# Transformer block with two-part attention and a top-4 mixture of experts

A Trainium2 kernel in raw Bass, and a series of changes to it. Each change is traced through the code, then its result is given.

The kernel runs one block on 256 tokens: the tensor engine projects, scores and mixes attention heads in eight PSUM banks, while the vector and scalar engines keep, bias and exponentiate what those banks hold. In the expert part the vector engine builds one-hot matrices, with which the tensor engine gathers up to 64 tokens for each of two experts into `xg`, through PSUM. The sync queue streams expert weights into `gu_ring` and `dn_ring`, and a runtime loop, with the last pair after it, handles 16 expert pairs per round, with more rounds when an expert has more than 64 tokens. Each expert half runs `gate_up`, the activation, `down` and `combine`, which adds into sums begun by `begin_sum`. Every engine has its own instruction stream, and named semaphores with counted waits order all sharing of banks, rings and SBUF buffers.

## The inputs

The reference program's inputs, by name, type and shape:

~~~text
x: float32 [1, 256, 1024]
attn_norm_w: float32 [1, 1024]
w_in: float32 [1, 1024, 3072]
diff_lambda_q1: float32 [1, 32]
diff_lambda_k1: float32 [1, 32]
diff_lambda_q2: float32 [1, 32]
diff_lambda_k2: float32 [1, 32]
diff_subln_w: float32 [1, 64]
w_out: float32 [1, 1024, 1024]
ffn_norm_w: float32 [1, 1024]
router_w: float32 [1, 1024, 32]
router_b: float32 [1, 32]
w_gate_up: float32 [1, 32, 1024, 2048]
b_gate_up: float32 [1, 32, 2048]
w_down: float32 [1, 32, 1024, 1024]
b_down: float32 [1, 32, 1024]
final_norm_w: float32 [1024]
~~~

## The kernel

This version passes the check below. Parts that the changes do not touch are left out, as marked.

~~~python
import numpy as np
import concourse.bass as bass
from concourse import mybir
from concourse.alu_op_type import AluOpType as ALU
from contextlib import ExitStack
F32 = mybir.dt.float32
I32 = mybir.dt.int32
U32 = mybir.dt.uint32
BF16 = mybir.dt.bfloat16
ACT = mybir.ActivationFunctionType
AX = mybir.AxisListType
P = 128
T, D = 256, 1024
TT = T // P
KT = D // P
HD = 64
NH = 8
DK = HD // 2
EPS = 1e-5
LAM_INIT = 0.8 - 0.6
NE, TOPK, FF = 32, 4, 1024
LIMIT, ALPHA = 7.0, 1.702
CAP = 64
PAIRS = NE // 2
ROUNDS = T // CAP
SLOPES = [2.0 ** (-8.0 * (i + 1) / (2 * NH)) for i in range(2 * NH)]
FAR = 1e30
WS = 2048
GUN, DNN = 8, 2
LAST = 5
def moe_block(nc, x, attn_norm_w, w_in, lq1, lk1, lq2, lk2, subln_w, w_out, ffn_norm_w, router_w, router_b,
              w_gate_up, b_gate_up, w_down, b_down, final_norm_w, out):
    ctx = ExitStack()
    with ctx:
        def sb(name, shape, dt=F32):
            return ctx.enter_context(nc.sbuf_tensor(name, shape, dt))
        def sem(name):
            return ctx.enter_context(nc.semaphore(name))
# ... lines 39 to 55 left out
        NB = 2 * FF + D
        dn_flat = dn_ring[:, :, :].rearrange("p s c -> p (s c)")
        bias_rows, bias_rest = dn_flat[:, 0:NB], dn_flat[:, 2 * WS:2 * WS + NB]
        def part(a, n):
            return shared[:, a:a + n]
# ... lines 61 to 101 left out
        psum = ctx.enter_context(nc.psum_tensor("psum", [P, 8, 512], F32))
# ... lines 103 to 175 left out
        gather_done = sem("gather_done")
        xg_ready = sem("xg_ready")
        gu_used = sem("gu_used")
        dn_used = sem("dn_used")
        sig_ready = sem("sig_ready")
        act_ready = sem("act_ready")
        bias_sel_ready = sem("bias_sel_ready")
        selT_done = sem("selT_done")
        combT_ready = sem("combT_ready")
        actT_done = sem("actT_done")
        actT_ready = sem("actT_ready")
        yrow_ready = sem("yrow_ready")
        dve_loop = sem("dve_loop")
        bias_used = sem("bias_used")
        sig_top = sem("sig_top")
        acc_done = sem("acc_done")
        tok = "b (a p) d -> p (b a) d"
        TURN_AT = {4: 0, 6: 1, 8: 2, 10: 3, 11: 4, 13: 5, 15: 6}
        DQK, DV, EQ, EK, EV = range(5)
        FILL = {0: [(DV, k) for k in range(4, KT)], 1: [(EQ, 2), (EQ, 3)], 2: [(EQ, 4), (EQ, 5), (EQ, 6)],
                3: [(EQ, 7), (EK, 0), (EK, 1)], 4: [(EK, 2), (EK, 3), (EK, 4)], 5: [(EK, 5), (EK, 6), (EK, 7)],
                6: [(EV, 0), (EV, 1)], 7: [(EV, 2), (EV, 3), (EV, 4)], 8: [(EV, 5), (EV, 6), (EV, 7)]}
        OUT = {9: [(0, 1), (0, 0)], 10: [(1, 0)], 11: [(2, 0)], 12: [(3, 0)], 13: [(1, 1)], 14: [(4, 0)], 15: [(5, 0)]}
        block = ctx.enter_context(nc.Block())
        @block.sync
        def _(sp):
            xv = x.rearrange(tok, p=P)
            sp.dma_start(xres[:, 0, :], xv[:, 0, :]).then_inc(x_in[0], 16)
            w_in_v = w_in.rearrange("o (k p) c -> p (o k) c", p=P)
            for k in range(2):
                sp.dma_start(gu_ring[:, 0, D * k:D * (k + 1)], w_in_v[:, k, 0:D]).then_inc(w_in_first[k], 16)
            for g in range(3):
                if g == 1:
                    for q in range(3):
                        rows = bias_rows[NE * q:NE * (q + 1), :]
                        sp.dma_start(rows[:, 0:2 * FF], b_gate_up[0, :, :]).then_inc(bias_in, 16)
                        sp.dma_start(rows[:, 2 * FF:NB], b_down[0, :, :]).then_inc(bias_in, 16)
                    for i, v in enumerate((lq1, lk1, lq2, lk2)):
                        sp.dma_start(lam_rows[:, i, :], v.broadcast_to([P, DK])).then_inc(small_in, 16)
                    sp.dma_start(rb[:, :], router_b.broadcast_to([P, NE])).then_inc(small_in, 16)
                for q in range(g == 0, 4):
                    s = 4 * g + q
                    sp.dma_start(gu_ring[:, s, :].rearrange("p (k c) -> p k c", k=2),
                                 w_in_v[:, 2 * q:2 * q + 2, D * g:D * (g + 1)]).then_inc(w_in_in[s], 16)
            w_out_v = w_out.rearrange("o (k p) c -> p (o k) c", p=P)
            gu_v = w_gate_up[0, :, :, :].rearrange("e (q p j) c -> p e q (j c)", p=P, j=2)
            dn_v = w_down[0, :, :, :].rearrange("e (q p k) c -> p e q (k c)", p=P, k=4)
            def load_gu(e, half, q):
                s = 4 * half + q
                sp.dma_start(gu_ring[:, 2 * s:2 * s + 2, :].rearrange("p (e j) c -> p e (j c)", e=1),
                             gu_v[:, bass.ds(e, 1), q, :]).then_inc(gu_in[s], 16)
            def load_dn(e, q):
                sp.dma_start(dn_ring[:, 2 * q:2 * q + 2, :].rearrange("p (e j) c -> p e (j c)", e=1),
                             dn_v[:, bass.ds(e, 1), q, :]).then_inc(dn_in[q], 16)
            for s in range(GUN):
                if s == 2:
                    sp.wait_ge(bias_split, 1)
                    for q in range(4):
                        sp.dma_start(dn_ring[:, q, :].rearrange("p (k c) -> p k c", k=2),
                                     w_out_v[:, 2 * q:2 * q + 2, :]).then_inc(w_out_in[q], 16)
                if s < 6:
                    sp.wait_ge((dqk_used, eq_used, ev_used)[s // 2], 2 * (s % 2) + 2)
                elif s == 6:
                    sp.wait_ge(ev_used, 4)
                    sp.wait_ge(scores_done, NH)
                else:
                    sp.wait_ge(scores_done, 2 * NH)
                    sp.wait_ge(pv_done, 2 * NH)
                load_gu(s // 4, s // 4, s % 4)
            sp.wait_ge(w_out_used, 8)
            load_dn(0, 0)
            sp.wait_ge(x1_done, 2 * TT)
            load_dn(0, 1)
            sp.wait_ge(rounds_ready, 1)
            more = sp.value_load(more_rounds[0:1, 0:1], min_val=0, max_val=ROUNDS - 1)
            def load_gu_half(j, e, half, chunks=range(4)):
                for q in chunks:
                    sp.wait_ge(gu_used, j * GUN + (4 * half + q + 1))
                    load_gu(e + half, half, q)
            def load_dn_first(j, e):
                for q in range(DNN):
                    sp.wait_ge(dn_used, j * (2 * DNN) + (DNN + q + 1))
                    load_dn(e, q)
            def load_dn_second(j, e):
                for q in range(DNN):
                    sp.wait_ge(dn_used, j * (2 * DNN) + (q + 1))
                    load_dn(e, q)
            with sp.Fori(0, more * PAIRS + (PAIRS - LAST)) as j:
# ... lines 264 to 279 left out
            load_dn_second(more * PAIRS + (PAIRS - 1), NE - 1)
            sp.wait_ge(gu_used, more * (PAIRS * GUN) + PAIRS * GUN)
            sp.dma_start(gu_ring[:, 0, 0:D], final_norm_w.rearrange("(a d) -> a d", a=1).broadcast_to([P, D]))\
                .then_inc(fw_in, 16)
            out_v = out.rearrange(tok, p=P)
            for a in range(TT):
                for c in range(2):
                    sp.wait_ge(h_ready, 2 * a + c + 1)
                    sp.dma_start(out_v[:, a, 512 * c:512 * (c + 1)], hmix[:, a, 512 * c:512 * (c + 1)])\
                        .then_inc(out_done, 16)
            sp.wait_ge(out_done, 16 * 2 * TT)
        @block.gpsimd
        def _(pool):
            count = [0]
            def link(ins):
                count[0] += 1
                ins.then_inc(pool_step, 1)
                pool.wait_ge(pool_step, count[0])
            def eye(m):
                link(nc.gpsimd.memset(m, 0.0))
                return nc.gpsimd.affine_select(out=m, in_=m, compare_op=ALU.not_equal, fill=1.0, base=0,
                                               pattern=[[-1, P]], channel_multiplier=1)
            eye(ident[:, :]).then_inc(tables, 1)
            nc.gpsimd.memset(ones_f, 1.0).then_inc(ones_made, 1)
            for dst in (dist_diff, dist_int):
                nc.gpsimd.iota(dst[:, T:T + P], pattern=[[-1, P]], base=0, channel_multiplier=1,
                               allow_small_or_imprecise_dtypes=True).then_inc(tables, 1)
                nc.gpsimd.iota(dst[:, 0:T], pattern=[[-1, T]], base=P, channel_multiplier=1,
                               allow_small_or_imprecise_dtypes=True).then_inc(tables, 1)
            nc.gpsimd.iota(iota[:, :], pattern=[[1, CAP]], base=0, channel_multiplier=0,
                           allow_small_or_imprecise_dtypes=True).then_inc(tables, 1)
            def rsqrt(n, src, dst):
                pool.wait_ge(ms_ready, n)
                nc.gpsimd.tensor_tensor(dst, src, st[:, 62:63].broadcast_to(list(dst.shape)), ALU.pow)\
                    .then_inc(rs_ready, 1)
            pool.wait_ge(consts, 1)
            rsqrt(1, st[:, 0:2], st[:, 2:4])
            for i in range(NH // 2):
                rsqrt(2 + i, st[:, 16:20], st[:, 20:24])
            pool.wait_ge(probs_ready, 2 * NH)
            link(nc.gpsimd.memset(ones, 1.0))
            nc.gpsimd.affine_select(out=tri, in_=ones, compare_op=ALU.is_gt, fill=0.0, base=0,
                                    pattern=[[1, P]], channel_multiplier=-1).then_inc(tri_made, 1)
            for a in range(TT):
                rsqrt(2 + NH // 2 + a, st[:, a:a + 1], st[:, 2 + a:3 + a])
            pool.wait_ge(logitsT_done, 1)
            nc.gpsimd.memset(yrow, 0.0).then_inc(yrow_ready, 1)
            nc.gpsimd.memset(combT, 0.0).then_inc(combT_ready, 1)
            for a in range(TT):
                rsqrt(4 + NH // 2 + a, st[:, a:a + 1], st[:, 2 + a:3 + a])
        @block.scalar
        def _(act):
            act.dma_start(xres[:, 1, :], x.rearrange(tok, p=P)[:, 1, :]).then_inc(x_in[1], 16)
            act.dma_start(prm_rows[0:8, :], attn_norm_w.rearrange("o (k p) -> (o k) p", p=P)).then_inc(prm_in, 16)
            act.dma_start(prm_rows[8:16, :], ffn_norm_w.rearrange("o (k p) -> (o k) p", p=P)).then_inc(prm_in, 16)
            for i in range(2):
                act.dma_start(prm[HD * i:HD * (i + 1), 16:17], subln_w.rearrange("o d -> d o")).then_inc(sub_in, 16)
            def squares(a):
                return nc.scalar.activation(hmix[:, a, :], xres[:, a, :], ACT.Square, accum_out=st[:, a:a + 1])
            act.wait_ge(consts, 1)
            nc.scalar.activation(st[:, 60:61], st[:, 62:63], ACT.Exp)
            act.wait_ge(prm_ready, 1)
            for b, turned in ((0, KT + 2), (2, KT + 6)):
                if b == 2:
                    for a in range(TT):
                        act.wait_ge(x_in[a], 16)
                        last = squares(a)
                    last.then_inc(sq_done, 1)
# ... lines 348 to 353 left out
            def keep_v(done, n, b0, c0):
                act.wait_ge(done, n)
                act.wait_ge(rs_ready, 1)
                for a in range(TT):
                    last = nc.scalar.activation(vS[:, a, c0:c0 + 512], bank[b0 + a][:, :], ACT.Copy,
                                                scale=st[:, 2 + a:3 + a])
                last.then_inc(v_ready, 1)
            def exps(g):
                act.wait_ge(max_ready, g + 1)
                s = scores[g % 2]
                lo, z = 24 + 4 * (g % 2), 32 + 4 * (g % 2)
                maps = 2 if g < NH else 1
                for c, w, i in ((0, T, 2), (T, P, 0)):
                    for m in range(maps):
                        acc = {"accum_out": st[:, z + i + m:z + i + m + 1]} if g < NH else {}
                        last = nc.scalar.activation(s[:, m, c:c + w], s[:, m, c:c + w], ACT.Exp,
                                                    bias=st[:, lo + i + m:lo + i + m + 1], scale=-1.0, **acc)
                last.then_inc(exp_done, 1)
            def turn_probs(g):
                act.wait_ge(probsT_done, g + 1)
                if g >= 1:
                    act.wait_ge(pv_done, g)
                nc.scalar.activation(probsT, bank[6][:, 0:384], ACT.Copy).then_inc(probsT_ready, 1)
# ... lines 377 to 387 left out
            def keep_mixT(kt):
                act.wait_ge(mixT_done, kt + 1)
                if kt == 0:
                    act.wait_ge(sub_ready, 1)
                scale = prm[:, 16:17] if kt < NH // 2 else 1.0
                nc.scalar.activation(mixT[:, kt, :], bank[7][:, P:P + T], ACT.Copy, scale=scale)\
                    .then_inc(mixT_ready, 1)
            exps(0)
            for g in range(2 * NH + 1):
# ... lines 397 to 410 left out
                if g == NH:
                    act.wait_ge(scores_read, NH)
                    act.dma_start(rw, router_w.rearrange("o (k p) e -> p (o k) e", p=P)).then_inc(rw_in, 16)
                    act.dma_start(ffn_p[:, :].rearrange("p (q j) -> p q j", j=2),
# ... lines 415 to 433 left out
            nc.scalar.activation(st[:, 61:62], st[:, 61:62], ACT.Sigmoid, scale=ALPHA).then_inc(sig_top, 1)
            def expert(j, half, last=False):
                def nth(m, c):
                    return j * (2 * m) + (m * half + c)
                def keep_y():
                    act.wait_ge(dn_used, nth(DNN, DNN))
                    nc.scalar.activation(yrow, bank[4][:, :], ACT.Copy).then_inc(yrow_ready, 1)
                def keep_comb():
                    act.wait_ge(selT_done, nth(1, 1))
                    nc.scalar.activation(combT, bank[7][:, 0:T], ACT.Copy).then_inc(combT_ready, 1)
                act.wait_ge(gu_used, nth(4, 4))
                nc.scalar.activation(sig_t, bank[2][:, :], ACT.Sigmoid, scale=ALPHA).then_inc(sig_ready, 1)
                act.wait_ge(actT_done, nth(1, 1))
                nc.scalar.activation(actT, bank[7][:, :], ACT.Copy).then_inc(actT_ready, 1)
                if last:
                    keep_comb()
                    keep_y()
                else:
                    keep_y()
                    keep_comb()
# ... lines 454 to 464 left out
        def _(pe):
            mm = nc.tensor.matmul
            def turn(dst, src, rows=P):
                return nc.tensor.transpose(dst, src, ident[0:rows, 0:rows])
            pe.wait_ge(tables, 1)
            def turn_x(a, k):
                c = T * (k % 2) + P * a
                turn(bank[4 + k // 2][:, c:c + P], xres[:, a, P * k:P * (k + 1)]).then_inc(hT_done, 1)
            def project(chunk, k):
                g = (0, 1, 1, 2, 2)[chunk]
                s = 4 * g + k // 2
                base = D * (k % 2)
                w = gu_ring[:, s, base:base + D]
                if s == 0:
                    pe.wait_ge(w_in_first[k], 16)
                elif chunk in (DQK, DV, EK) and k % 2 == 0:
                    pe.wait_ge(w_in_in[s], 16)
                if chunk in (DQK, EQ, EK):
                    b0, m0, n = {DQK: (0, 0, 8), EQ: (0, 4, 4), EK: (2, 0, 4)}[chunk]
                    for m in range(n):
                        b, c = b0 + m // 2, T * (m % 2)
                        last = mm(bank[b][:, c:c + T], w[:, P * (m0 + m):P * (m0 + m + 1)], hT[:, k, :],
                                  start=(k == 0 and m % 2 == 0), stop=(k == KT - 1), skip_group_check=True)
                else:
                    b0, v0 = {DV: (6, 0), EV: (0, 512)}[chunk]
                    for a in range(TT):
                        last = mm(bank[b0 + a][:, :], hT[:, k, P * a:P * (a + 1)], w[:, v0:v0 + 512],
                                  start=(k == 0), stop=(k == KT - 1))
                if chunk in (DQK, EQ, EV) and k % 2:
                    last.then_inc({DQK: dqk_used, EQ: eq_used, EV: ev_used}[chunk], 1)
                if chunk == DV and k == KT - 1:
                    last.then_inc(dv_done, 1)
                if chunk == EK and k == KT - 1:
                    last.then_inc(ek_done, 1)
            pe.wait_ge(x_in[0], 16)
            for k in range(KT):
                turn_x(0, k)
            pe.wait_ge(prm_in, 16 * 2)
            turn(bank[0][:, 0:16], prm_rows, 16).then_inc(prmT_done, 1)
            pe.wait_ge(x_in[1], 16)
            for k in range(4):
                turn_x(1, k)
            for k in range(KT):
# ... lines 508 to 516 left out
                if k in (0, 1, 4, 5):
                    pe.wait_ge(hT_ready_a, (1, 2, 0, 0, 3, 4)[k])
                elif k % 2 == 0:
                    pe.wait_ge(hT_ready_v, (0, 0, 1, 0, 0, 0, 2)[k])
                project(DQK, k)
            def score(g):
                if g in (0, 4, NH):
                    pe.wait_ge(qk_ready, {0: 2, 4: 4, NH: 8}[g])
                if g >= 1:
                    pe.wait_ge(scores_read, g)
                h = g % NH
                maps = 2 if g < NH else 1
                rows = HD // maps
                for m in range(maps):
                    r0 = HD * (h % 2) + rows * m
                    tq, tk = (h // 2, 4 + h // 2) if g < NH else (8 + h // 2, 12 + h // 2)
                    q, k = qkT[r0:r0 + rows, tq, :], qkT[r0:r0 + rows, tk, :]
                    mm(bank[4 + m][:, 0:T], q[:, P:T], k, start=True, stop=True)
                    last = mm(bank[4 + m][:, T:T + P], q[:, 0:P], k[:, 0:P], start=True, stop=True)
                last.then_inc(scores_done, 1)
            def turn_probs(g):
                pe.wait_ge(probs_ready, g + 1)
                if g == 0:
                    pe.wait_ge(v_ready, 1)
                if g >= 1:
                    pe.wait_ge(probsT_ready, g)
                for b in range(3):
                    last = turn(bank[6][:, P * b:P * (b + 1)], probs[g % 2][:, P * b:P * (b + 1)])
                last.then_inc(probsT_done, 1)
            def pv(g):
                pe.wait_ge(probsT_ready, g + 1)
                if g >= 1:
                    pe.wait_ge(pv_read, g)
# ... lines 550 to 557 left out
                mm(bank[7][:, HD:P], pt[:, 0:P], v[:, 0, :], start=True, stop=False)
                mm(bank[7][:, HD:P], pt[:, P:T], v[:, 1, :], start=False, stop=True).then_inc(pv_done, 1)
            def turn_mix(kt, g):
                if kt < NH // 2:
                    pe.wait_ge(mix_ready, kt + 1)
                pe.wait_ge(pv_read, g - 1)
                if kt >= 1:
                    pe.wait_ge(mixT_ready, kt)
                for a in range(TT):
                    last = turn(bank[7][:, P + P * a:2 * P + P * a], hmix[:, a, P * kt:P * (kt + 1)])
                last.then_inc(mixT_done, 1)
            def out_half(kt, a, c):
                pe.wait_ge(mixT_ready, kt + 1)
                if kt == 0 and a == 1:
                    pe.wait_ge(qk_ready, 8)
                if kt == 0 and a == 0:
                    pe.wait_ge(v_ready, 2)
# ... lines 575 to 582 left out
            def out_project(kt, a):
                for c in range(2):
                    out_half(kt, a, c)
            project(DV, 0)
            project(DV, 1)
            score(0)
            project(DV, 2)
            project(DV, 3)
            for g in range(2 * NH):
                if g == 1:
                    pe.wait_ge(qk_ready, 3)
                    project(EQ, 0)
                    project(EQ, 1)
                if g >= 1:
                    turn_probs(g - 1)
                if g + 1 < 2 * NH:
                    score(g + 1)
                for i, (chunk, k) in enumerate(FILL.get(g, ())):
                    if k == 0:
                        pe.wait_ge(qk_ready, {EK: 4, EV: 6}[chunk])
                    project(chunk, k)
                    if i == 0 and g in TURN_AT:
                        turn_mix(TURN_AT[g], g)
                if g in TURN_AT and TURN_AT[g] >= NH // 2:
                    turn_mix(TURN_AT[g], g)
                for i, (kt, a) in enumerate(OUT.get(g, ())):
                    out_project(kt, a)
                    if i == 0 and g in TURN_AT and TURN_AT[g] < NH // 2:
                        turn_mix(TURN_AT[g], g)
                if g >= 1:
                    pv(g - 1)
            def turn_x1(a, k):
                pe.wait_ge(x1_ready, 2 * a + 1 + k // 4)
                b, c = ((4 + k // 4, P * (k % 4)) if a == 0 else (6, P * k) if k < 4 else (7, P * (k - 4)) if k < 6
                        else (5, P * (k - 6)))
                turn(bank[b][:, c:c + P], xres[:, a, P * k:P * (k + 1)]).then_inc(x1T_done, 1)
            def router_logits(a):
                for k in range(KT):
# ... lines 621 to 631 left out
            def turn_logits(a):
                pe.wait_ge(logitsT_ready, a + 1)
                turn(bank[2 * a + 1][:, 0:P], logitsT[:, P * a:P * (a + 1)]).then_inc(logits_done, 1)
            def begin_sum(a, c):
                return mm(bank[(0, 5)[a] + c][:, :], ident[:, :], xres[:, a, 512 * c:512 * (c + 1)], start=True,
                          stop=True, skip_group_check=True)
            def count_before(dst, parts):
                for i, (m, a) in enumerate(parts):
                    for k in range(TOPK):
                        last = mm(dst, m, sel_k[:, a, k, :], start=(i == 0 and k == 0),
                                  stop=(i == len(parts) - 1 and k == TOPK - 1))
                return last
# ... lines 644 to 659 left out
            out_project(7, 1)
            pe.wait_ge(tri_made, 1)
            pe.wait_ge(chosen_ready, 1)
            count_before(bank[4][:, 0:NE], [(tri, 0)]).then_inc(pos_done, 1)
            for k in range(KT):
                turn_x1(1, k)
            router_logits(1)
            turn_logits(1)
            begin_sum(0, 0)
            begin_sum(0, 1).then_inc(bias_used, 1)
            pe.wait_ge(chosen_ready, 2)
            count_before(bank[4][:, NE:2 * NE], [(ones, 0), (tri, 1)]).then_inc(pos_done, 1)
            begin_sum(1, 0)
            def gather(v):
                pe.wait_ge(sel_ready, v)
                for k in range(KT):
                    b, c = 2 + k // 4, P * (k % 4)
                    for a in range(TT):
                        rows = xres[:, a, :].rearrange("t (q p j) -> t q j p", p=P, j=2)[:, k // 2, k % 2, :]
                        last = mm(bank[b][:, c:c + P], rows, sel[:, a, :, :].rearrange("p e n -> p (e n)"),
                                  start=(a == 0), stop=(a == TT - 1))
                    if k % 4 == 3:
                        last.then_inc(gather_done, 1)
            def turn_sel(v):
                pe.wait_ge(selg_ready, v)
                for a in range(TT):
                    last = turn(bank[7][:, P * a:P * (a + 1)], selg[:, a, :, :].rearrange("p e n -> p (e n)"))
                last.then_inc(selT_done, 1)
            def combine(v):
                pe.wait_ge(yrow_ready, v)
                pe.wait_ge(combT_ready, v)
                for a in range(TT):
                    for c in range(2):
                        rows = slice(CAP * c, CAP * (c + 1))
                        last = mm(bank[(0, 5)[a] + c][:, :], combT[rows, P * a:P * (a + 1)], yrow[rows, :], start=False,
                                  stop=True, skip_group_check=True)
                    yield last
            def add_bias(b, c, col, half):
                return mm(bank[b][CAP * c:CAP * (c + 1), :], bias_sel[half][0:3 * NE, :], bias3[0:3 * NE, col:col + 512],
                          start=True, stop=False, skip_group_check=True)
            def gate_up_bias(v, half, gathered=None):
                pe.wait_ge(bias_sel_ready, v)
                for b in range(2):
                    if gathered is not None:
                        pe.wait_ge(xg_ready, gathered * 2 + (b - 1))
                    for c in range(2):
                        add_bias(2 + b, c, FF * b + 512 * c, half)
            def gate_up(j, half):
                for k in range(KT):
                    s = 4 * half + k // 2
                    if k % 2 == 0:
                        pe.wait_ge(gu_in[s], j * 16 + 16)
                    for b in range(2):
                        for c in range(2):
                            w0 = FF * b + 512 * c
                            last = mm(bank[2 + b][CAP * c:CAP * (c + 1), :], xg[:, k, CAP * half:CAP * (half + 1)],
                                      gu_ring[:, 8 * half + k, w0:w0 + 512], start=False, stop=(k == KT - 1),
                                      skip_group_check=True)
                    if k % 2:
                        last.then_inc(gu_used, 1)
            def down(j, half):
                for k in range(KT):
                    q = k // 4
                    if k % 4 == 0:
                        pe.wait_ge(dn_in[q], j * 32 + 16 * (half + 1))
                    a0 = P * (k % 4) + CAP * (k // 4)
                    for c in range(2):
                        w0 = D * (k % 2) + 512 * c
                        last = mm(bank[4][CAP * c:CAP * (c + 1), :], actT[:, a0:a0 + CAP],
                                  dn_ring[:, k // 2, w0:w0 + 512], start=False, stop=(k == KT - 1),
                                  skip_group_check=True)
                    if k % 4 == 3:
                        last.then_inc(dn_used, 1)
            def expert(j, half, last_one=False):
                def nth(m, c):
                    return j * (2 * m) + (m * half + c)
                gate_up(j, half)
                list(combine(nth(1, 1)))
                for c in range(2):
                    last = add_bias(4, c, 2 * FF + 512 * c, half)
                last.then_inc(bias_used, 1)
                pe.wait_ge(act_ready, nth(1, 1))
                for c in range(4):
                    last = turn(bank[7][:, P * c:P * (c + 1)], act_t.rearrange("n (p k) -> n k p", k=4)[:, c, :])
                last.then_inc(actT_done, 1)
                if half == 0:
                    gate_up_bias(nth(1, 2), 1)
                elif not last_one:
                    gather(j + 2)
                pe.wait_ge(actT_ready, nth(1, 1))
                if last_one:
                    turn_sel(nth(1, 1))
                    down(j, half)
                    return
                down(j, half)
                turn_sel(nth(1, 1))
                if half == 1:
                    gate_up_bias(nth(1, 2), 0, j + 2)
            gather(1)
            begin_sum(1, 1)
            count_before(bank[4][:, 2 * NE:3 * NE], [(ones, 0), (ones, 1)]).then_inc(counts_done, 1)
            pe.wait_ge(rounds_ready, 1)
            more = pe.value_load(more_rounds[0:1, 0:1], min_val=0, max_val=ROUNDS - 1)
            gate_up_bias(1, 0, 1)
            with pe.Fori(0, more * PAIRS + (PAIRS - 1)) as j:
                expert(j, 0)
                expert(j, 1)
            expert(more * PAIRS + (PAIRS - 1), 0)
            expert(more * PAIRS + (PAIRS - 1), 1, last_one=True)
            for last in combine(more * (2 * PAIRS) + (2 * PAIRS + 1)):
                last.then_inc(acc_done, 1)
        @block.vector
        def _(dve):
            V = nc.vector
            count = [0]
            def link(ins):
                count[0] += 1
                ins.then_inc(dve_step, 1)
                dve.wait_ge(dve_step, count[0])
            dve.wait_ge(tables, 6)
            V.memset(st[:, 62:63], -0.5).then_inc(consts, 1)
# ... lines 781 to 790 left out
            def mean_square(rs_count, sums, value):
                dve.wait_ge(sums, value)
                V.tensor_scalar(st[:, 0:2], st[:, 0:2], 1.0 / D, EPS, ALU.mult, ALU.add).then_inc(ms_ready, 1)
                dve.wait_ge(rs_ready, rs_count)
# ... lines 795 to 808 left out
            def keep_qk(t0, b, scale):
                V.scalar_tensor_tensor(out=qkT[:, t0:t0 + 2, :], in0=bank[b][:, :].rearrange("p (m t) -> p m t", m=2),
                                       scalar=scale, in1=rs_row.unsqueeze(1).broadcast_to([P, 2, T]), op0=ALU.mult,
                                       op1=ALU.mult).then_inc(qk_ready, 1)
            def rest_of_bias(n):
                rows = slice(NE * (2 - n), 2 * NE)
                link(V.tensor_tensor(bias_rest[rows, :], (bias_rows if n == 2 else bias_rest)[rows, :], bias3[rows, :],
                                     ALU.subtract))
            def bias_part(n):
                rows = slice(NE * (2 - n), 2 * NE)
                return V.tensor_copy(bias3[rows, :], bias_rest[rows, :])
# ... lines 820 to 834 left out
            def negated_scores(g):
                dve.wait_ge(scores_done, g + 1)
                slope = SLOPES[2 * (g % NH) + (g >= NH)]
                dist = dist_diff if g < NH else dist_dil
                maps = 2 if g < NH else 1
                s = scores[g % 2]
                V.scalar_tensor_tensor(out=s[:, 0:maps, :], in0=dist.unsqueeze(1).broadcast_to([P, maps, T + P]),
                                       scalar=slope, in1=psum[:, 4:4 + maps, 0:T + P], op0=ALU.mult,
                                       op1=ALU.subtract).then_inc(scores_read, 1)
                dve.wait_ge(scores_read, g + 1)
                for c, w, i in ((0, T, 2), (T, P, 0)):
                    lo = 24 + 4 * (g % 2) + i
# ... lines 847 to 871 left out
            def norm_pair(kt):
                dve.wait_ge(pv_read, 2 * kt + 2)
                hv = hmix[:, :, P * kt:P * (kt + 1)]
                sq = posm[:, :, 0:P]
                link(V.tensor_tensor(sq, hv, hv, ALU.mult))
                link(V.tensor_reduce(st[:, 12:16].rearrange("p (a h) -> p a h", a=TT),
                                     sq.rearrange("p a (h d) -> p a h d", d=HD), AX.X, ALU.add))
                V.tensor_scalar(st[:, 16:20], st[:, 12:16], 1.0 / HD, EPS, ALU.mult, ALU.add).then_inc(ms_ready, 1)
                dve.wait_ge(rs_ready, 2 + kt)
                hv4 = hv.rearrange("p a (h d) -> p a h d", d=HD)
                rs = st[:, 20:24].rearrange("p (a h) -> p a h", a=TT).unsqueeze(3).broadcast_to([P, TT, 2, HD])
                V.tensor_tensor(hv4, hv4, rs, ALU.mult).then_inc(mix_ready, 1)
# ... lines 884 to 893 left out
            for g in range(2 * NH):
# ... lines 895 to 904 left out
                if g == NH - 2:
                    dve.wait_ge(ek_done, 1)
                    for h in range(2):
                        keep_qk(12 + 2 * h, 2 + h, 1.0)
                if g >= 3 and g % 2 == 1 and g <= NH + 1:
                    norm_pair((g - 3) // 2)
                if g == 4:
                    dve.wait_ge(eq_used, 4)
                    for h in range(2):
                        keep_qk(8 + 2 * h, h, HD ** -0.5)
            dve.wait_ge(rw_in, 16)
            V.tensor_tensor(rw, rw, prm[:, 8:16].unsqueeze(2).broadcast_to([P, KT, NE]), ALU.mult).then_inc(rw_ready, 1)
            link(V.tensor_copy(iota_e, iota[:, 0:NE]))
            link(V.memset(posm[:, :, :], -1.0))
            link(V.tensor_reduce(expert_of[:, 0:NE], ident[:, 0:3 * NE].rearrange("p (q e) -> p e q", q=3), AX.X, ALU.add))
            link(V.tensor_copy(expert_of[:, NE:NE + 1], expert_of[:, 0:1]))
            def add_x1(a):
                for c in range(2):
                    dve.wait_ge(x1_done, 2 * a + c + 1)
                    xs = xres[:, a, 512 * c:512 * (c + 1)]
                    V.tensor_tensor(xs, xs, bank[2 * a + c][:, :], ALU.add).then_inc(x1_ready, 1)
            def keep_x1T(a, turned, b, k0, n):
                dve.wait_ge(x1T_done, turned)
                V.tensor_copy(x1T[a][:, k0:k0 + n, :].rearrange("p k t -> p (k t)"), bank[b][:, 0:P * n])\
                    .then_inc(x1T_ready_v, 1)
            def mean_of(a):
                dve.wait_ge(sq_done, 2 + a)
                V.tensor_scalar(st[:, a:a + 1], st[:, a:a + 1], 1.0 / D, EPS, ALU.mult, ALU.add).then_inc(ms_ready, 1)
            def keep_logits(a):
                dve.wait_ge(logitsT_done, a + 1)
                V.tensor_copy(logitsT[:, P * a:P * (a + 1)], bank[2 * a][:, 0:P]).then_inc(logitsT_ready, 1)
            wide = [P, TOPK, NE]
            def choose_experts(a):
                dve.wait_ge(logits_done, a + 1)
                link(V.tensor_reduce(logits[:, a, :], bank[2 * a + 1][:, 0:P].rearrange("p (s e) -> p e s", s=4), AX.X,
                                     ALU.add))
                dve.wait_ge(rs_ready, 2 + NH // 2 + a)
# ... lines 942 to 952 left out
            def positions(a):
                dve.wait_ge(pos_done, a + 1)
                link(V.scalar_tensor_tensor(out=slot0[:, a, :], in0=bank[4][:, NE * a:NE * (a + 1)], scalar=1.0,
                                            in1=chosen[:, a, :], op0=ALU.add, op1=ALU.mult))
                link(V.tensor_scalar(posm[:, a, 2:2 + NE], slot0[:, a, :], 1.0, None, ALU.subtract))
            def first_sel(a):
                link(V.tensor_tensor(sel[:, a, :, :], posm[:, a, 2:4].unsqueeze(2).broadcast_to([P, 2, CAP]),
                                     iota[:, :].unsqueeze(1).broadcast_to([P, 2, CAP]), ALU.is_equal))
                flat = sel[:, a, :, :].rearrange("p e n -> p (e n)")
                return V.tensor_scalar(flat, flat, st[:, 2 + a:3 + a], None, ALU.mult)
# ... lines 963 to 980 left out
            link(V.tensor_tensor(top_e[:, :, 0:TOPK], top_e[:, :, 0:TOPK],
                                 st[:, 52:54].unsqueeze(2).broadcast_to([P, TT, TOPK]), ALU.mult))
            link(V.tensor_tensor(selg_k, sel_k, top_e[:, :, 0:TOPK].unsqueeze(3).broadcast_to(wide2), ALU.mult))
            link(V.tensor_reduce(gates[:, :, 0:NE], selg_k.rearrange("p a k e -> p a e k"), AX.X, ALU.add))
            link(V.tensor_copy(gates[:, :, NE:NE + 1], gates[:, :, 0:1]))
            four = [P, TT, 2, CAP]
            def one_hot(dst, c, n):
                return V.tensor_tensor(dst, posm[:, :, bass.ds(c, n)].unsqueeze(3).broadcast_to(four),
                                       iota[:, :].unsqueeze(1).unsqueeze(1).broadcast_to(four), ALU.is_equal)
            def choose(pos_c, gate_c, chain):
                chain(one_hot(selg, pos_c, 1))
                V.tensor_tensor(selg, selg, gates[:, :, bass.ds(gate_c, 1)].unsqueeze(3).broadcast_to(four),
                                ALU.mult).then_inc(selg_ready, 1)
            def choose_bias(e, half):
                V.tensor_copy(bias_sel[half][0:3 * NE, :],
                              expert_of[0:3 * NE, bass.ds(e, 1)].broadcast_to([3 * NE, CAP])).then_inc(bias_sel_ready, 1)
            def keep_xg(v):
                for b in range(2):
                    dve.wait_ge(gather_done, v * 2 + (b - 1))
                    V.tensor_tensor(xg[:, 4 * b:4 * b + 4, :], bank[2 + b][:, :].rearrange("p (k n) -> p k n", k=4),
                                    ffn_p[:, 4 * b:4 * b + 4].unsqueeze(2).broadcast_to([P, 4, P]), ALU.mult)\
                        .then_inc(xg_ready, 1)
            for r in range(1, ROUNDS):
                link(V.tensor_scalar(posm[:, :, 2 + NE * r:2 + NE * (r + 1)], slot0, 1.0 + CAP * r, None, ALU.subtract))
            choose_bias(0, 0)
            dve.wait_ge(ffn_in, 16)
            keep_xg(1)
            dve.wait_ge(counts_done, 1)
            link(V.reduce_max(st[:, 54:55], bank[4][:, 2 * NE:3 * NE], AX.X))
            link(V.tensor_scalar(st[:, 55:56], st[:, 54:55], float(CAP), 1.0, ALU.is_gt, ALU.add))
            for r in range(2, ROUNDS):
                link(V.scalar_tensor_tensor(out=st[:, 55:56], in0=st[:, 54:55], scalar=float(CAP * r), in1=st[:, 55:56],
                                            op0=ALU.is_gt, op1=ALU.add))
            V.tensor_scalar(more_rounds[:, :], st[:, 55:56], 1.0, None, ALU.subtract).then_inc(rounds_ready, 1)
            choose(2, 0, link)
            dve.wait_ge(sig_top, 1)
            dve.wait_ge(rounds_ready, 1)
            more = dve.value_load(more_rounds[0:1, 0:1], min_val=0, max_val=ROUNDS - 1)
            STEPS = 7
            def expert(j, half, chain, last=False, last_pair=False):
                def nth(m, c):
                    return j * (2 * m) + (m * half + c)
                i = j % PAIRS
                if not last:
                    dve.wait_ge(bias_used, nth(1, 1))
                    choose_bias(i * 2 + (half + 1), 1 - half)
                if half == 0 and not last_pair:
                    dve.wait_ge(gather_done, j * 2 + 2)
                    chain(one_hot(sel, j * 2 + 4, 2))
                    flat = sel[:, :, :, :].rearrange("p a e n -> p a (e n)")
                    V.tensor_tensor(flat, flat, st[:, 2:4].unsqueeze(2).broadcast_to([P, TT, P]), ALU.mult)\
                        .then_inc(sel_ready, 1)
                dve.wait_ge(gu_used, nth(4, 4))
                chain(V.tensor_scalar(up_t, bank[3][:, :], 1.0 - LIMIT, 1.0 + LIMIT, ALU.max, ALU.min))
                dve.wait_ge(sig_ready, nth(1, 1))
                chain(V.scalar_tensor_tensor(out=up_t, in0=bank[2][:, :], scalar=LIMIT, in1=up_t, op0=ALU.min,
                                             op1=ALU.mult))
                V.scalar_tensor_tensor(out=act_t, in0=sig_t, scalar=st[:, 61:62], in1=up_t, op0=ALU.min,
                                       op1=ALU.mult).then_inc(act_ready, 1)
                if last:
                    return
                if half == 1:
                    keep_xg(j + 2)
                dve.wait_ge(selT_done, nth(1, 1))
                choose(j * 2 + (half + 3), i * 2 + (half + 1), chain)
            def pair(j, last_pair=False):
                at = [0]
                def chain(ins):
                    at[0] += 1
                    ins.then_inc(dve_loop, 1)
                    dve.wait_ge(dve_loop, j * STEPS + at[0])
                expert(j, 0, chain, last_pair=last_pair)
                expert(j, 1, chain, last=last_pair, last_pair=last_pair)
# ... lines 1054 to 1065 left out
_INS = ['x', 'attn_norm_w', 'w_in', 'diff_lambda_q1', 'diff_lambda_k1', 'diff_lambda_q2', 'diff_lambda_k2',
        'diff_subln_w', 'w_out', 'ffn_norm_w', 'router_w', 'router_b', 'w_gate_up', 'b_gate_up', 'w_down', 'b_down',
        'final_norm_w']
def kernel(**inputs):
# ... lines 1070 to 1073 left out
    for name in _INS:
        a = np.ascontiguousarray(inputs[name])
        arrays[f"in_{name}_dram"] = a
        args.append(nc.dram_tensor(f"in_{name}_dram", a.shape, mybir.dt.from_np(a.dtype), kind="ExternalInput").ap())
    out = nc.dram_tensor("out_0_dram", (1, T, D), F32, kind="ExternalOutput").ap()
# ... lines 1079 to 1082 left out
~~~

## The check

Each version is built for the chip and then run in the instruction-level simulator with its race detector on. The run must end, and the outputs must be finite and agree with the reference within bounds. A version can fail by a data race (a PSUM bank conflict among them), a semaphore race, a deadlock, NaN or inf, wrong values, a read of memory that it has not written, or a refusal by the build. The simulator fills memory that was never written with NaN and refuses most reads of bytes that still belong to an earlier tile.

## Change 1, to the kernel above

~~~diff
--- before.py
+++ after.py
@@ -190,6 +190,7 @@
         sig_top = sem("sig_top")
         acc_done = sem("acc_done")
         tok = "b (a p) d -> p (b a) d"
+        XG_BANKS = ((2, 3), (7, 6))
         TURN_AT = {4: 0, 6: 1, 8: 2, 10: 3, 11: 4, 13: 5, 15: 6}
         DQK, DV, EQ, EK, EV = range(5)
         FILL = {0: [(DV, k) for k in range(4, KT)], 1: [(EQ, 2), (EQ, 3)], 2: [(EQ, 4), (EQ, 5), (EQ, 6)],
@@ -669,11 +670,11 @@
             begin_sum(0, 1).then_inc(bias_used, 1)
             pe.wait_ge(chosen_ready, 2)
             count_before(bank[4][:, NE:2 * NE], [(ones, 0), (tri, 1)]).then_inc(pos_done, 1)
-            begin_sum(1, 0)
-            def gather(v):
+            count_before(bank[4][:, 2 * NE:3 * NE], [(ones, 0), (ones, 1)]).then_inc(counts_done, 1)
+            def gather(v, first=False):
                 pe.wait_ge(sel_ready, v)
                 for k in range(KT):
-                    b, c = 2 + k // 4, P * (k % 4)
+                    b, c = XG_BANKS[first][k // 4], P * (k % 4)
                     for a in range(TT):
                         rows = xres[:, a, :].rearrange("t (q p j) -> t q j p", p=P, j=2)[:, k // 2, k % 2, :]
                         last = mm(bank[b][:, c:c + P], rows, sel[:, a, :, :].rearrange("p e n -> p (e n)"),
@@ -704,9 +705,11 @@
                         pe.wait_ge(xg_ready, gathered * 2 + (b - 1))
                     for c in range(2):
                         add_bias(2 + b, c, FF * b + 512 * c, half)
-            def gate_up(j, half):
+            def gate_up(j, half, first=False):
                 for k in range(KT):
                     s = 4 * half + k // 2
+                    if first and k % 4 == 0:
+                        pe.wait_ge(xg_ready, k // 4 + 1)
                     if k % 2 == 0:
                         pe.wait_ge(gu_in[s], j * 16 + 16)
                     for b in range(2):
@@ -733,7 +736,6 @@
             def expert(j, half, last_one=False):
                 def nth(m, c):
                     return j * (2 * m) + (m * half + c)
-                gate_up(j, half)
                 list(combine(nth(1, 1)))
                 for c in range(2):
                     last = add_bias(4, c, 2 * FF + 512 * c, half)
@@ -755,16 +757,20 @@
                 turn_sel(nth(1, 1))
                 if half == 1:
                     gate_up_bias(nth(1, 2), 0, j + 2)
-            gather(1)
+            gate_up_bias(1, 0)
+            gather(1, first=True)
+            gate_up(0, 0, first=True)
+            begin_sum(1, 0)
             begin_sum(1, 1)
-            count_before(bank[4][:, 2 * NE:3 * NE], [(ones, 0), (ones, 1)]).then_inc(counts_done, 1)
             pe.wait_ge(rounds_ready, 1)
             more = pe.value_load(more_rounds[0:1, 0:1], min_val=0, max_val=ROUNDS - 1)
-            gate_up_bias(1, 0, 1)
             with pe.Fori(0, more * PAIRS + (PAIRS - 1)) as j:
                 expert(j, 0)
+                gate_up(j, 1)
                 expert(j, 1)
+                gate_up(j + 1, 0)
             expert(more * PAIRS + (PAIRS - 1), 0)
+            gate_up(more * PAIRS + (PAIRS - 1), 1)
             expert(more * PAIRS + (PAIRS - 1), 1, last_one=True)
             for last in combine(more * (2 * PAIRS) + (2 * PAIRS + 1)):
                 last.then_inc(acc_done, 1)
@@ -918,6 +924,10 @@
             link(V.memset(posm[:, :, :], -1.0))
             link(V.tensor_reduce(expert_of[:, 0:NE], ident[:, 0:3 * NE].rearrange("p (q e) -> p e q", q=3), AX.X, ALU.add))
             link(V.tensor_copy(expert_of[:, NE:NE + 1], expert_of[:, 0:1]))
+            def choose_bias(e, half):
+                V.tensor_copy(bias_sel[half][0:3 * NE, :],
+                              expert_of[0:3 * NE, bass.ds(e, 1)].broadcast_to([3 * NE, CAP])).then_inc(bias_sel_ready, 1)
+            choose_bias(0, 0)
             def add_x1(a):
                 for c in range(2):
                     dve.wait_ge(x1_done, 2 * a + c + 1)
@@ -991,20 +1001,16 @@
                 chain(one_hot(selg, pos_c, 1))
                 V.tensor_tensor(selg, selg, gates[:, :, bass.ds(gate_c, 1)].unsqueeze(3).broadcast_to(four),
                                 ALU.mult).then_inc(selg_ready, 1)
-            def choose_bias(e, half):
-                V.tensor_copy(bias_sel[half][0:3 * NE, :],
-                              expert_of[0:3 * NE, bass.ds(e, 1)].broadcast_to([3 * NE, CAP])).then_inc(bias_sel_ready, 1)
-            def keep_xg(v):
+            def keep_xg(v, first=False):
                 for b in range(2):
                     dve.wait_ge(gather_done, v * 2 + (b - 1))
-                    V.tensor_tensor(xg[:, 4 * b:4 * b + 4, :], bank[2 + b][:, :].rearrange("p (k n) -> p k n", k=4),
+                    V.tensor_tensor(xg[:, 4 * b:4 * b + 4, :], bank[XG_BANKS[first][b]][:, :].rearrange("p (k n) -> p k n", k=4),
                                     ffn_p[:, 4 * b:4 * b + 4].unsqueeze(2).broadcast_to([P, 4, P]), ALU.mult)\
                         .then_inc(xg_ready, 1)
             for r in range(1, ROUNDS):
                 link(V.tensor_scalar(posm[:, :, 2 + NE * r:2 + NE * (r + 1)], slot0, 1.0 + CAP * r, None, ALU.subtract))
-            choose_bias(0, 0)
             dve.wait_ge(ffn_in, 16)
-            keep_xg(1)
+            keep_xg(1, first=True)
             dve.wait_ge(counts_done, 1)
             link(V.reduce_max(st[:, 54:55], bank[4][:, 2 * NE:3 * NE], AX.X))
             link(V.tensor_scalar(st[:, 55:56], st[:, 54:55], float(CAP), 1.0, ALU.is_gt, ALU.add))
~~~

The change counts tokens per expert right after the second `pos_done` count, in `bank[4]`, sends the first gather to banks 7 and 6, and issues each `gate_up` ahead of its `expert` call. Two things are to be checked: whether the count's write to `bank[4]` is kept apart from the read in `positions(1)`, and whether `begin_sum(1, 1)` writes `bank[6]` only after `keep_xg(1, first=True)` has read it.

`positions(1)` on the vector engine waits at `dve.wait_ge(pos_done, a + 1)`, so for 2, and then reads `bank[4][:, NE * a:NE * (a + 1)]`, columns 32 to 63. `pos_done` becomes 2 with the last matmul of the count into `bank[4][:, NE:2 * NE]`. The next tensor line is the added count into `bank[4][:, 2 * NE:3 * NE]`: two parts times `TOPK` = 4, eight matmuls over all 128 partitions. No wait separates the two counts, and `pos_done` says nothing about the eight matmuls, so they can write bank 4 while the vector engine reads it. The columns differ, but the Trainium skill's page "PSUM — Partial Sum Buffer" states that two engines on one bank and quadrant collide whatever bytes they touch. This pair is unordered.

`begin_sum(1, 1)` writes bank `(0, 5)[1] + 1` = 6. `keep_xg(1, first=True)` reads bank 6 at `b` = 1 and raises `xg_ready` to 2. `gate_up(0, 0, first=True)`, earlier in the tensor stream, waits for 2 at `k` = 4. That place is ordered; the race is in bank 4.

Verdict: it fails with a data race.

Result: the version failed with a data race.

~~~text
PsumBankConflict: PSUM bank conflict (core 0): DVE READ(psum) and the earlier PE WRITE(psum) both use PSUM bank 4, partitions 0-31, and nothing orders them: the earlier instruction is PE instruction #427 and engine DVE is only synchronized with PE instructions through #419. Two engines may not access one 2048-byte PSUM bank within the same 32-partition quadrant at the same time, reads included and whether or not their bytes overlap (here partitions 0-127 on PE and 0-127 on DVE): the bank is one single-ported RAM per partition and the hardware does not arbitrate. On trn2 the NEFF runs to completion and NRT reports TRAINIUM_NC_ERROR_TYPE_PSUM_COLLISION (NRT_EXEC_COMPLETED_WITH_ERR, code 1004), a colliding read can return corrupted data and a colliding Activation or DVE write is mostly dropped; measured for every pairing of a PE write, an Activation read or write and a DVE read or write in one block, clean across quadrants and across banks. Order the two with a semaphore wait, or put them on different banks. (neuron-cc's scheduler fences such pairs, in a pass concourse does not run; Tile serializes the accesses to each PSUM bank.)
[cut]
~~~

## Change 2, to the kernel above

~~~diff
--- before.py
+++ after.py
@@ -190,6 +190,7 @@
         sig_top = sem("sig_top")
         acc_done = sem("acc_done")
         tok = "b (a p) d -> p (b a) d"
+        XG_BANKS = ((2, 3), (7, 6))
         TURN_AT = {4: 0, 6: 1, 8: 2, 10: 3, 11: 4, 13: 5, 15: 6}
         DQK, DV, EQ, EK, EV = range(5)
         FILL = {0: [(DV, k) for k in range(4, KT)], 1: [(EQ, 2), (EQ, 3)], 2: [(EQ, 4), (EQ, 5), (EQ, 6)],
@@ -669,11 +670,11 @@
             begin_sum(0, 1).then_inc(bias_used, 1)
             pe.wait_ge(chosen_ready, 2)
             count_before(bank[4][:, NE:2 * NE], [(ones, 0), (tri, 1)]).then_inc(pos_done, 1)
-            begin_sum(1, 0)
-            def gather(v):
+            count_before(bank[5][:, 0:NE], [(ones, 0), (ones, 1)]).then_inc(counts_done, 1)
+            def gather(v, first=False):
                 pe.wait_ge(sel_ready, v)
                 for k in range(KT):
-                    b, c = 2 + k // 4, P * (k % 4)
+                    b, c = XG_BANKS[first][k // 4], P * (k % 4)
                     for a in range(TT):
                         rows = xres[:, a, :].rearrange("t (q p j) -> t q j p", p=P, j=2)[:, k // 2, k % 2, :]
                         last = mm(bank[b][:, c:c + P], rows, sel[:, a, :, :].rearrange("p e n -> p (e n)"),
@@ -704,9 +705,11 @@
                         pe.wait_ge(xg_ready, gathered * 2 + (b - 1))
                     for c in range(2):
                         add_bias(2 + b, c, FF * b + 512 * c, half)
-            def gate_up(j, half):
+            def gate_up(j, half, first=False):
                 for k in range(KT):
                     s = 4 * half + k // 2
+                    if first and k % 4 == 0:
+                        pe.wait_ge(xg_ready, k // 4 + 1)
                     if k % 2 == 0:
                         pe.wait_ge(gu_in[s], j * 16 + 16)
                     for b in range(2):
@@ -733,7 +736,6 @@
             def expert(j, half, last_one=False):
                 def nth(m, c):
                     return j * (2 * m) + (m * half + c)
-                gate_up(j, half)
                 list(combine(nth(1, 1)))
                 for c in range(2):
                     last = add_bias(4, c, 2 * FF + 512 * c, half)
@@ -755,16 +757,20 @@
                 turn_sel(nth(1, 1))
                 if half == 1:
                     gate_up_bias(nth(1, 2), 0, j + 2)
-            gather(1)
+            gate_up_bias(1, 0)
+            gather(1, first=True)
+            gate_up(0, 0, first=True)
             begin_sum(1, 1)
-            count_before(bank[4][:, 2 * NE:3 * NE], [(ones, 0), (ones, 1)]).then_inc(counts_done, 1)
             pe.wait_ge(rounds_ready, 1)
+            begin_sum(1, 0)
             more = pe.value_load(more_rounds[0:1, 0:1], min_val=0, max_val=ROUNDS - 1)
-            gate_up_bias(1, 0, 1)
             with pe.Fori(0, more * PAIRS + (PAIRS - 1)) as j:
                 expert(j, 0)
+                gate_up(j, 1)
                 expert(j, 1)
+                gate_up(j + 1, 0)
             expert(more * PAIRS + (PAIRS - 1), 0)
+            gate_up(more * PAIRS + (PAIRS - 1), 1)
             expert(more * PAIRS + (PAIRS - 1), 1, last_one=True)
             for last in combine(more * (2 * PAIRS) + (2 * PAIRS + 1)):
                 last.then_inc(acc_done, 1)
@@ -918,6 +924,10 @@
             link(V.memset(posm[:, :, :], -1.0))
             link(V.tensor_reduce(expert_of[:, 0:NE], ident[:, 0:3 * NE].rearrange("p (q e) -> p e q", q=3), AX.X, ALU.add))
             link(V.tensor_copy(expert_of[:, NE:NE + 1], expert_of[:, 0:1]))
+            def choose_bias(e, half):
+                V.tensor_copy(bias_sel[half][0:3 * NE, :],
+                              expert_of[0:3 * NE, bass.ds(e, 1)].broadcast_to([3 * NE, CAP])).then_inc(bias_sel_ready, 1)
+            choose_bias(0, 0)
             def add_x1(a):
                 for c in range(2):
                     dve.wait_ge(x1_done, 2 * a + c + 1)
@@ -991,22 +1001,18 @@
                 chain(one_hot(selg, pos_c, 1))
                 V.tensor_tensor(selg, selg, gates[:, :, bass.ds(gate_c, 1)].unsqueeze(3).broadcast_to(four),
                                 ALU.mult).then_inc(selg_ready, 1)
-            def choose_bias(e, half):
-                V.tensor_copy(bias_sel[half][0:3 * NE, :],
-                              expert_of[0:3 * NE, bass.ds(e, 1)].broadcast_to([3 * NE, CAP])).then_inc(bias_sel_ready, 1)
-            def keep_xg(v):
+            def keep_xg(v, first=False):
                 for b in range(2):
                     dve.wait_ge(gather_done, v * 2 + (b - 1))
-                    V.tensor_tensor(xg[:, 4 * b:4 * b + 4, :], bank[2 + b][:, :].rearrange("p (k n) -> p k n", k=4),
+                    V.tensor_tensor(xg[:, 4 * b:4 * b + 4, :], bank[XG_BANKS[first][b]][:, :].rearrange("p (k n) -> p k n", k=4),
                                     ffn_p[:, 4 * b:4 * b + 4].unsqueeze(2).broadcast_to([P, 4, P]), ALU.mult)\
                         .then_inc(xg_ready, 1)
             for r in range(1, ROUNDS):
                 link(V.tensor_scalar(posm[:, :, 2 + NE * r:2 + NE * (r + 1)], slot0, 1.0 + CAP * r, None, ALU.subtract))
-            choose_bias(0, 0)
             dve.wait_ge(ffn_in, 16)
-            keep_xg(1)
+            keep_xg(1, first=True)
             dve.wait_ge(counts_done, 1)
-            link(V.reduce_max(st[:, 54:55], bank[4][:, 2 * NE:3 * NE], AX.X))
+            link(V.reduce_max(st[:, 54:55], bank[5][:, 0:NE], AX.X))
             link(V.tensor_scalar(st[:, 55:56], st[:, 54:55], float(CAP), 1.0, ALU.is_gt, ALU.add))
             for r in range(2, ROUNDS):
                 link(V.scalar_tensor_tensor(out=st[:, 55:56], in0=st[:, 54:55], scalar=float(CAP * r), in1=st[:, 55:56],
~~~

The change counts tokens per expert earlier, in `bank[5]`, sends the first gather to banks 7 and 6, and issues each `gate_up` ahead of its `expert` call. Two things are to be checked: whether banks 2 and 3 have no pending reader when `gate_up_bias(1, 0)` writes them, and whether the counts in `bank[5]` stay intact until `reduce_max` has read them, before `begin_sum(1, 0)`.

`add_x1(1)` reads banks 2 and 3 and raises `x1_ready` to 3 and 4, for which `turn_x1(1, k)` waits. `keep_logits(1)` reads bank 2 and raises `logitsT_ready` to 2, for which `turn_logits(1)` waits. `choose_experts(1)` reduces `bank[3]` inside `link`, which holds the vector engine until the read is over; the tensor engine then waits at `pe.wait_ge(chosen_ready, 2)` before counting `sel_k` of that half. `gate_up_bias(1, 0)` stands behind all three waits, so these reads are finished.

The eight count matmuls fill `bank[5][:, 0:NE]`, at the place where the kernel above already wrote bank 5 with `begin_sum(1, 0)`, and raise `counts_done`. Up to `pe.wait_ge(rounds_ready, 1)` the tensor engine writes banks 2 and 3 (`gate_up_bias`, `gate_up`), 7 and 6 (`gather`) and 6 (`begin_sum(1, 1)`, behind the `xg_ready` waits of `gate_up(0, 0, first=True)`, so after `keep_xg` has read banks 7 and 6). `reduce_max` reads bank 5 inside `link`, and `rounds_ready` is raised by a later vector instruction, so `begin_sum(1, 0)` overwrites counts already read.

With N = 16 * `more` + 15 trips, `gate_up` is called 2N + 2 times; at four increments each, `gu_used` ends at 128 * (`more` + 1), the value that the sync engine's last wait asks for.

Verdict: it passes the check.

Result: the version passed the check.

## Change 3, on top of change 2

~~~diff
--- before.py
+++ after.py
@@ -201,7 +201,8 @@
         @block.sync
         def _(sp):
             xv = x.rearrange(tok, p=P)
-            sp.dma_start(xres[:, 0, :], xv[:, 0, :]).then_inc(x_in[0], 16)
+            for a in range(TT):
+                sp.dma_start(xres[:, a, :], xv[:, a, :]).then_inc(x_in[a], 16)
             w_in_v = w_in.rearrange("o (k p) c -> p (o k) c", p=P)
             for k in range(2):
                 sp.dma_start(gu_ring[:, 0, D * k:D * (k + 1)], w_in_v[:, k, 0:D]).then_inc(w_in_first[k], 16)
@@ -330,7 +331,6 @@
                 rsqrt(4 + NH // 2 + a, st[:, a:a + 1], st[:, 2 + a:3 + a])
         @block.scalar
         def _(act):
-            act.dma_start(xres[:, 1, :], x.rearrange(tok, p=P)[:, 1, :]).then_inc(x_in[1], 16)
             act.dma_start(prm_rows[0:8, :], attn_norm_w.rearrange("o (k p) -> (o k) p", p=P)).then_inc(prm_in, 16)
             act.dma_start(prm_rows[8:16, :], ffn_norm_w.rearrange("o (k p) -> (o k) p", p=P)).then_inc(prm_in, 16)
             for i in range(2):
~~~

The change issues the load of `xres[:, 1, :]` from the sync queue, right after that of `xres[:, 0, :]`, instead of from the scalar queue. Two things are to be checked: whether every first reader of `xres[:, 1, :]` is ordered behind `x_in[1]` whichever queue issues the load, and whether `x_in[1]` receives exactly one increment of 16.

The tensor engine's first reads of `xres[:, 1, :]` are `turn_x(1, k)`, which stand behind `pe.wait_ge(x_in[1], 16)`. The scalar engine's read is `squares(a)`, behind `act.wait_ge(x_in[a], 16)`. Later tensor reads, such as `turn_x1(1, k)`, follow the same wait in that engine's stream. The vector engine's `add_x1(1)` waits for `x1_done` of 3, for output products that the tensor engine issues after that wait. Both waits on `x_in[1]` name the semaphore and not the issuing queue. The Trainium skill's page "DMA: Bandwidth & Descriptors" states that the full 16 means that all data has landed, for DMAs issued from either queue. Each reader is therefore behind the landed data.

`for a in range(TT)` has two trips, and `.then_inc(x_in[a], 16)` gives each semaphore one increment: `x_in[0]` for the first load, `x_in[1]` for the second. The scalar block's load, the other source of `x_in[1]`, is deleted, so the count goes from 0 to 16 once and the waits for 16 cannot pass on part of two loads.

The destination and the source rows are those of the deleted line, since `xv` is `x.rearrange(tok, p=P)`. No wait precedes the load on the sync queue, so it starts freely and both waits are met.

Verdict: it passes the check.

Result: the version passed the check.

## Change 4, on top of change 3

~~~diff
--- before.py
+++ after.py
@@ -331,6 +331,7 @@
                 rsqrt(4 + NH // 2 + a, st[:, a:a + 1], st[:, 2 + a:3 + a])
         @block.scalar
         def _(act):
+            act.dma_start(xres[:, 1, :], x.rearrange(tok, p=P)[:, 1, :]).then_inc(x_in[1], 16)
             act.dma_start(prm_rows[0:8, :], attn_norm_w.rearrange("o (k p) -> (o k) p", p=P)).then_inc(prm_in, 16)
             act.dma_start(prm_rows[8:16, :], ffn_norm_w.rearrange("o (k p) -> (o k) p", p=P)).then_inc(prm_in, 16)
             for i in range(2):
~~~

The change adds a load of `xres[:, 1, :]` on the scalar queue, incrementing `x_in[1]` by 16, beside the same load on the sync queue. Two things are to be checked: whether all writes to `xres[:, 1, :]` are ordered against each other, and whether a wait for 16 on `x_in[1]` means that no load is still writing those bytes.

In the version it starts from, the sync block's loop issues `sp.dma_start(xres[:, a, :], xv[:, a, :])` for `a` = 0 and 1. The added line, first in the scalar block, writes `xres[:, 1, :]` too, from the same rows of `x`. Neither queue has a wait ahead of its load: one is the first instruction of its block, the other the second. The Trainium skill's page "DMA: Bandwidth & Descriptors" states that queues do not order DMAs against each other and that only a waited completion semaphore does. Two writes to the same bytes are thus in flight with no order between them, which is a data race.

Each load covers 128 partitions, hence 16 engines with one increment each, and `x_in[1]` ends at 32. `pe.wait_ge(x_in[1], 16)` and `act.wait_ge(x_in[a], 16)` still ask for 16. Eight engines that finish both loads supply 16 while the other eight have landed nothing. The two loads carry equal bytes, but the wait no longer means that either is complete, so on a chip `turn_x(1, 0)` could read partitions not yet filled.

Verdict: it fails with a data race.

Result: the version failed with a data race.

~~~text
RaceCondition: Single-core race (core 0)
WRITE(xres) without proper synchronization with prior op WRITE(xres) that updates x_in1 to 16, but this WRITE only waited on x_in1 >= 0. Both are SDMA packets (numbered per (queue, engine) ring, over the whole run, in the order their producers registered them): prior is packets on HWDGE queue of Activation (qActDynamicHW) engines 0,1,2,3,4,5,6,7,8,9,10,11,12,13,14,15 (#0 on engine 0); current is packets on HWDGE queue of SP (qSPDynamicHW) engines 0,1,2,3,4,5,6,7,8,9,10,11,12,13,14,15 (#1 on engine 0): different DMA queues, and nothing but a waited semaphore orders packets across queues. Remedy [cut]
[cut]
~~~

## Change 5, on top of change 2

~~~diff
--- before.py
+++ after.py
@@ -757,20 +757,16 @@
                 turn_sel(nth(1, 1))
                 if half == 1:
                     gate_up_bias(nth(1, 2), 0, j + 2)
-            gate_up_bias(1, 0)
-            gather(1, first=True)
-            gate_up(0, 0, first=True)
+            gather(1)
             begin_sum(1, 1)
+            count_before(bank[4][:, 2 * NE:3 * NE], [(ones, 0), (ones, 1)]).then_inc(counts_done, 1)
             pe.wait_ge(rounds_ready, 1)
-            begin_sum(1, 0)
             more = pe.value_load(more_rounds[0:1, 0:1], min_val=0, max_val=ROUNDS - 1)
+            gate_up_bias(1, 0, 1)
             with pe.Fori(0, more * PAIRS + (PAIRS - 1)) as j:
                 expert(j, 0)
-                gate_up(j, 1)
                 expert(j, 1)
-                gate_up(j + 1, 0)
             expert(more * PAIRS + (PAIRS - 1), 0)
-            gate_up(more * PAIRS + (PAIRS - 1), 1)
             expert(more * PAIRS + (PAIRS - 1), 1, last_one=True)
             for last in combine(more * (2 * PAIRS) + (2 * PAIRS + 1)):
                 last.then_inc(acc_done, 1)
~~~

The change replaces the tensor engine's prologue with `gather(1)`, a count into `bank[4]` and `gate_up_bias(1, 0, 1)`, and removes `begin_sum(1, 0)` and the `gate_up` calls around `expert`. Two things are to be checked: whether `keep_xg(1, first=True)` reads the banks that `gather(1)` writes, and whether every `gu_used` value waited for is reached.

`gather(1)` leaves `first` false, so it takes `XG_BANKS[0]` and writes banks 2 and 3; its last matmul raises `gather_done` to 2. `keep_xg(1, first=True)` takes `XG_BANKS[1]` and reads banks 7 and 6, which this gather did not fill. Its read of bank 6, at `b` = 1, waits only for `gather_done` to be 2. The tensor line right after `gather(1)` is `begin_sum(1, 1)`, which writes bank `(0, 5)[1] + 1` = 6. The deleted `gate_up(0, 0, first=True)` held the waits on `xg_ready` at this point. The tensor engine now writes bank 6 while the vector engine may read it, on the same partitions and with no semaphore between: a bank conflict, and the values read are not the gathered tokens either.

As for `gu_used`, only `gate_up` raises it, and the diff deletes its four calls; `expert` in the version it starts from contains none. The count stays 0, while the vector and scalar engines' first `expert` halves wait for `nth(4, 4)` = 4. That standstill is a second fault. It lies after `keep_xg` in the vector stream, so the conflict in bank 6 is met first.

Verdict: it fails with a data race.

Result: the version failed with a data race.

~~~text
PsumBankConflict: PSUM bank conflict (core 0): DVE READ(psum) and the earlier PE WRITE(psum) both use PSUM bank 6, partitions 0-31, and nothing orders them: the earlier instruction is PE instruction #444 and engine DVE is only synchronized with PE instructions through #443. Two engines may not access one 2048-byte PSUM bank within the same 32-partition quadrant at the same time, reads included and whether or not their bytes overlap (here partitions 0-127 on PE and 0-127 on DVE): the bank is one single-ported RAM per partition and the hardware does not arbitrate. On trn2 the NEFF runs to completion and NRT reports TRAINIUM_NC_ERROR_TYPE_PSUM_COLLISION (NRT_EXEC_COMPLETED_WITH_ERR, code 1004), a colliding read can return corrupted data and a colliding Activation or DVE write is mostly dropped; measured for every pairing of a PE write, an Activation read or write and a DVE read or write in one block, clean across quadrants and across banks. Order the two with a semaphore wait, or put them on different banks. (neuron-cc's scheduler fences such pairs, in a pass concourse does not run; Tile serializes the accesses to each PSUM bank.)
[cut]
~~~
